# Transformer block with two attention types and a product-key expert layer

A Trainium2 kernel in Tile, and a series of changes to it. Each change is traced through the code, then its result is given.

The kernel projects 512 tokens, runs a softmax and a stick-breaking attention, normalizes, and routes each token to 16 experts per head through top-16 searches on Vector. Token blocks 0 and 1 fetch expert rows with indirect DMAs from GpSimd and accumulate them on Vector. Blocks 2 and 3 run densely: Tensor forms 128 hidden columns with `h_part`, Scalar applies Gelu, one-hot matmuls build the gate matrix, of which all but the last 16 tokens goes through `gd`, and `y_mm` accumulates the output in PSUM. Column weights `us` pass through four `w` slots of `wst`, and the first `LEAD` columns run ahead while routing is still going on. Tile supplies all waits from tile accesses; inside `tc.manual_schedule()` each engine keeps the written order, so a slot that is not free stalls everything behind it on that engine.

## The inputs

The reference program's inputs, by name, type and shape:

~~~text
x: float32 [1, 512, 1024]
w_in: float32 [1, 1024, 3072]
w_out: float32 [1, 1024, 1024]
ln1_g: float32 [1, 1024]
ln1_b: float32 [1, 1024]
peer_wq: float32 [1, 1024, 2048]
peer_sub_keys: float32 [1, 8, 2, 128, 128]
peer_u: float32 [1, 16384, 1024]
peer_v: float32 [1, 16384, 1024]
ln2_g: float32 [1, 1024]
ln2_b: float32 [1, 1024]
~~~

## The kernel

This version passes the check below.

~~~python
from contextlib import ExitStack
from itertools import cycle
import numpy as np
import concourse.bass as bass
import concourse.tile as tile
from concourse import mybir
from concourse._compat import with_exitstack
F32 = mybir.dt.float32
F32R = mybir.dt.float32r
BF16 = mybir.dt.bfloat16
I32 = mybir.dt.int32
U32 = mybir.dt.uint32
AF = mybir.ActivationFunctionType
OP = mybir.AluOpType
AX = mybir.AxisListType
PSUM = bass.MemoryType.PSUM
P = 128
S = 512
D = 1024
KD = D // P
NT = S // P
HD = 64
NH = 8
PH = 8
TOPK = 16
NSEL = PH * TOPK
ALPHA = float(np.float32(2.0 ** 0.25))
EPS = 1e-5
NEG = -1.0e30
FMIN = -3.0e38
CUTS = [16, 8, 5, 4, 3, 2, 2, 2] + [1] * 8
OFFS = [sum(CUTS[:i]) for i in range(16)]
NCAND = sum(CUTS)
def make_consts():
    half = 8
    inv_freq = (np.float32(500000.0) ** (-np.arange(half, dtype=np.float32) * np.float32(2.0) / np.float32(16))).astype(np.float32)
    ang = np.arange(S, dtype=np.float32)[:, None] * inv_freq[None, :]
    c, s_ = np.cos(ang), np.sin(ang)
    cs = np.concatenate([c, c, -s_, s_], axis=1).astype(np.float32)
    cs = np.ascontiguousarray(cs.reshape(NT, P, 32).transpose(1, 0, 2))
    t = np.arange(P)[:, None]
    s = np.arange(P)[None, :]
    blocks = []
    for delta in range(NT - 1, -1, -1):
        d = delta * P + t - s
        mult = ((d >= 0) & (d <= 128)).astype(np.float64) + ((d >= 0) & (d % 4 == 0)) + ((d >= 0) & (d % 16 == 0))
        with np.errstate(divide="ignore"):
            blocks.append(np.where(mult > 0, -np.log(mult), -NEG))
    mask_a = np.concatenate(blocks, axis=1).astype(np.float32)
    mask_b = np.where(t < s, 0.0, NEG).astype(np.float32)
    tri = np.where(t >= s, -1.0, 0.0).astype(np.float32)
    offs = np.array(OFFS, np.float32)
    doff = np.diff(np.array([0] + OFFS, np.float32))
    iota = np.arange(16, dtype=np.float32)
    small = np.concatenate([offs, doff, iota, np.arange(P, dtype=np.float32)])
    small = np.ascontiguousarray(np.broadcast_to(small[None, :], (P, 48 + P)).astype(np.float32))
    return {"c_cs": cs, "c_maska": mask_a, "c_maskb": mask_b, "c_tri": tri, "c_small": small,
            "c_ident": np.eye(P, dtype=np.float32)}
PARTS = (0,), (1, 2, 3)
SPAN = slice(0, P), slice(P, S)
ND = S - 2 * P
GRP = 16
NG32 = ND // GRP
CG = 8
TG = 4
LEAD = 30
KT = 6
MIXB = (2, 1, 2)
PRE0 = 40
HSTEP = 2
GSTEP = 24
GBUF = 3
GB1, GB2 = 5, 4
NG = 4 * P
GEND = P - 8
WBUF = 4
GST = 64
MAGIC = 12582912.0
PRE = 2 * P - 8
@with_exitstack
def build(ctx, nc, tc, a):
    def open_pool(stack, name, side, bufs=1, space=None):
        kw = {"space": space} if space is not None else {}
        return stack.enter_context(tc.tile_pool(name=name, bufs=bufs, side=side, **kw))
    const = open_pool(ctx, "const", "left")
    keep = open_pool(ctx, "keep", "left")
    ps_h = open_pool(ctx, "ps_h", "left", 2, PSUM)
    front = ctx.enter_context(ExitStack())
    ps_f = open_pool(front, "ps_f", "right", 1, PSUM)
    gat = open_pool(ctx, "gat", "right")
    rqs = ExitStack()
    rp = open_pool(rqs, "rp", "right")
    xsp = open_pool(rqs, "xsp", "right")
    wsp = open_pool(rqs, "wsp", "right")
    rq = open_pool(rqs, "rq", "right")
    wst = open_pool(ctx, "wst", "left", 2)
    qs = ExitStack()
    qkv = open_pool(qs, "qkv", "left")
    work = open_pool(qs, "work", "left", 2)
    qws = ExitStack()
    qw = open_pool(qws, "qw", "left")
    def high(pool, src, shape, nm, bufs=2):
        hi = pool.tile(shape, F32R, name=nm + "h", bufs=bufs)
        lo = pool.tile(shape, F32R, name=nm + "l", bufs=bufs)
        nc.scalar.activation(hi, src, AF.Copy)
        return hi, lo
    def low(src, parts):
        nc.vector.tensor_sub(parts[1], src, parts[0].bitcast(F32))
    def mm3(ps, ah, al, bh, bl, first, last, **kw):
        nc.tensor.matmul(ps, ah, bh, start=first, stop=False, **kw)
        nc.tensor.matmul(ps, ah, bl, start=False, stop=False, **kw)
        nc.tensor.matmul(ps, al, bh, start=False, stop=last, **kw)
    def wload(src, shape):
        w = wst.tile(shape, F32, name="w", bufs=WBUF)
        nc.sync.dma_start(w, src)
        parts = high(wsp, w, shape, "w")
        low(w, parts)
        return parts
    def bank(nm):
        return (ps_h if nm == "h" else ps_f).tile([P, 512], F32, name=nm, bufs={"h": 2, "mm": 3}.get(nm, 1))
    def half_stats(r, st, i):
        nc.vector.bn_stats(st[:, i], r[:, i * 512:(i + 1) * 512])
    def stats_tile():
        return keep.tile([P, 2, 6], F32, name="st", bufs=4)
    def stats(st):
        mv = keep.tile([P, 2], F32, name="mv", bufs=2)
        nc.vector.bn_aggr(mv, st.rearrange("p a b -> p (a b)"))
        w = keep.tile([P, 4], F32, name="lw", bufs=2)
        nc.vector.tensor_scalar_add(w[:, 0:1], mv[:, 1:2], EPS)
        nc.scalar.activation(w[:, 1:2], w[:, 0:1], AF.Ln)
        nc.scalar.activation(w[:, 2:3], w[:, 1:2], AF.Exp, scale=-0.5)
        nc.vector.tensor_mul(w[:, 3:4], w[:, 2:3], w[:, 2:3])
        nc.vector.tensor_mul(w[:, 3:4], w[:, 3:4], w[:, 0:1])
        nc.vector.tensor_scalar(w[:, 3:4], w[:, 3:4], -0.5, 1.5, op0=OP.mult, op1=OP.add)
        nc.vector.tensor_mul(w[:, 2:3], w[:, 2:3], w[:, 3:4])
        return mv, w[:, 2:3]
    def transpose4(src):
        tr = bank("tr").rearrange("p (j t) -> p j t", j=4)
        for j in range(4):
            nc.tensor.transpose(tr[:, j], src[:, j * P:(j + 1) * P], ident)
        return tr
    nc.scalar.preload_act_table_set("natural_log_exp_and_others")
    ones = const.tile([P, 1], F32, name="ones")
    nc.vector.memset(ones, 1.0)
    x2 = keep.tile([P, NT, D], F32, name="x2")
    gate0 = keep.tile([P, NSEL], F32, name="gate0")
    eidx = keep.tile([P, NSEL], I32, name="eidx")
    hg = keep.tile([P, NSEL], F32, name="hg")
    gate1 = keep.tile([P, NSEL], F32, name="gate1")
    eidx1 = keep.tile([P, NSEL], I32, name="eidx1")
    hg1 = keep.tile([P, NSEL], F32, name="hg1")
    gd = tc.dram_tile([P, P // CG, NG32 - 1, CG, GRP], F32, name="gd")
    xh = xsp.tile([P, KD, S], F32R, name="x2h")
    xl = xsp.tile([P, KD, S], F32R, name="x2l")
    x0f = xsp.tile([P, KD, P], F32, name="x0f")
    kA = qkv.tile([P, 4, S], F32, name="kA")
    kB = qkv.tile([P, 4, S], F32, name="kB")
    qA, qB = {}, {}
    v = qkv.tile([P, NT, D], F32, name="v")
    ident = const.tile([P, P], F32, name="c_ident")
    cs = const.tile([P, NT, 32], F32, name="c_cs")
    small = const.tile([P, 48 + P], F32, name="c_small")
    iota = small[:, 48:]
    def xs(tb, k):
        sl = slice(tb * P, (tb + 1) * P)
        return xh[:, k, sl], xl[:, k, sl]
    def xm(pair, k):
        return xh[:, k, SPAN[pair]], xl[:, k, SPAN[pair]]
    def um(ps, n):
        return ps.rearrange("p (b t) -> p b t", b=n)
    def load_x(pair, k):
        t = qw.tile([P, 3 * P], F32, name="xt", bufs=2)[:, :P * len(PARTS[pair])]
        nc.sync.dma_start(t, a["xT"][:, k, SPAN[pair]])
        return t
    def split_x(pair, k, t):
        h, l = xm(pair, k)
        nc.scalar.activation(h, t, AF.Copy)
        nc.vector.tensor_sub(l, t, h.bitcast(F32))
    def rotary(q, tb):
        c_ = cs[:, tb, None, :]
        t1 = qw.tile([P, NH, 16], F32, name="t1")
        t2 = qw.tile([P, NH, 16], F32, name="t2")
        nc.vector.tensor_mul(t1, q[:, :, 0:16], c_[:, :, 0:16].to_broadcast([P, NH, 16]))
        nc.vector.tensor_mul(t2[:, :, 0:8], q[:, :, 8:16], c_[:, :, 16:24].to_broadcast([P, NH, 8]))
        nc.vector.tensor_mul(t2[:, :, 8:16], q[:, :, 0:8], c_[:, :, 24:32].to_broadcast([P, NH, 8]))
        nc.vector.tensor_add(q[:, :, 0:16], t1, t2)
    def turn(q, dst):
        tr = bank("tr").rearrange("p (j t) -> p j t", j=4)
        for j in range(4):
            nc.tensor.transpose(tr[:, j], q[:, 2 * j:2 * j + 2].rearrange("p h d -> p (h d)"), ident)
        nc.scalar.activation(dst, tr, AF.Copy)
    def project_in(pair):
        tbs = PARTS[pair]
        n = len(tbs)
        for g, (kind, dst, scale) in enumerate((("rot", kA, 1.0), ("tok", 0, 1.0), ("rot", qA, -0.125), ("t", kB, 1.0),
                                                ("tok", 512, 1.0), ("t", qB, 0.125))):
            if isinstance(dst, dict):
                dst[pair] = qkv.tile([P, 4, n * P], F32, name=f"q{'AB'[dst is qB]}{pair}")
                dst = dst[pair]
            elif kind != "tok":
                dst = dst[:, :, SPAN[pair]]
            pst = None if kind == "t" and pair else [bank("mm") for _ in range(n)]
            wd, kn = (256, 4) if kind == "t" else (512, 2)
            for i in range(4):
                ch, kq = (i // 2, i % 2) if kind == "t" else (0, i)
                src = a["w_in"][g, i].rearrange("p (k c) -> p k c", k=kn)
                if g == 0:
                    w = wst.tile([P, 2, 512], F32, name="w", bufs=WBUF)
                    wh, wl = (wsp.tile([P, 2, 512], F32R, name=n_, bufs=2) for n_ in ("wh", "wl"))
                    xt = []
                    for k in range(2):
                        (nc.scalar if pair == 0 else nc.sync).dma_start(w[:, k], src[:, k])
                        xt.append(load_x(pair, 2 * kq + k))
                    for k in range(2):
                        nc.scalar.activation(wh[:, k], w[:, k], AF.Copy)
                        split_x(pair, 2 * kq + k, xt[k])
                        low(w[:, k], (wh[:, k], wl[:, k]))
                else:
                    wh, wl = wload(src, [P, kn, wd])
                if kind == "t" and pair and kq == 0:
                    pst = [bank("mm") for _ in range(2)]
                for k in range(kn):
                    kk = kn * kq + k
                    if kind == "t" and pair:
                        for j in range(2):
                            sl = slice(j * P, (j + 1) * P)
                            mm3(pst[j][:, :n * P], wh[:, k, sl], wl[:, k, sl], *xm(pair, kk), kk == 0, kk == KD - 1)
                    else:
                        for t in range(n):
                            mm3(pst[t][:, ch * wd:(ch + 1) * wd], *xs(tbs[t], kk), wh[:, k], wl[:, k], kk == 0, kk == KD - 1)
                if kind == "t" and pair and kq == 1:
                    for j in range(2):
                        nc.scalar.activation(dst[:, 2 * ch + j], pst[j][:, :n * P], AF.Copy, scale=scale)
                yield
            if pair == 0 and g == 0:
                for t, n_ in ((ident, "c_ident"), (cs, "c_cs"), (small, "c_small")):
                    nc.gpsimd.dma_start(t, a[n_])
            if kind == "tok":
                for t in range(n):
                    nc.scalar.activation(v[:, tbs[t], dst:dst + 512], pst[t], AF.Copy)
            elif kind == "rot" or pair == 0:
                for t in range(n):
                    q = qw.tile([P, NH, HD], F32, name="q", bufs=2)
                    nc.scalar.activation(q.rearrange("p h d -> p (h d)"), pst[t], AF.Copy, scale=scale)
                    if kind == "rot":
                        rotary(q, tbs[t])
                    turn(q, dst[:, :, t * P:(t + 1) * P])
    def heads_a(tb, done):
        n = (tb + 1) * P
        nm = work.tile([P, NH], F32, name="nm", bufs=3)
        z = work.tile([P, NH], F32, name="z", bufs=3)
        rz = work.tile([P, NH], F32, name="rz", bufs=3)
        po = bank("h")
        for h in range(NH):
            rows = slice((h % 2) * 64, (h % 2) * 64 + 64)
            ps = bank(next(tags))
            nc.tensor.matmul(ps[:, :n], qA[tb > 0][rows, h // 2, max(tb - 1, 0) * P:max(tb, 1) * P], kA[rows, h // 2, :n], start=True, stop=True)
            s_ = work.tile([P, 512], F32, name="su", bufs=4)
            nc.vector.tensor_tensor_reduce(s_[:, :n], ps[:, :n], maska[:, (3 - tb) * P:], 1.0, 3.0e38,
                                           op0=OP.add, op1=OP.min, accum_out=nm[:, h:h + 1])
            nc.scalar.activation(s_[:, :n], s_[:, :n], AF.Exp, bias=nm[:, h:h + 1], scale=-1.0, accum_out=z[:, h:h + 1])
            tr = ps.rearrange("p (b t) -> p b t", b=4)
            for kb in range(tb + 1):
                nc.tensor.transpose(tr[:, kb], s_[:, kb * P:(kb + 1) * P], ident)
            pT = s_.rearrange("p (b t) -> p b t", b=4)
            nc.scalar.activation(pT[:, :tb + 1], tr[:, :tb + 1], AF.Copy)
            for kb in range(tb + 1):
                nc.tensor.matmul(po[:, h * HD:(h + 1) * HD], pT[:, kb], v[:, kb, h * HD:(h + 1) * HD], start=kb == 0, stop=kb == tb)
            yield
        o = work.tile([P, 512], F32, name="o", bufs=3)
        nc.vector.reciprocal(rz, z)
        nc.vector.tensor_mul(o.rearrange("p (h d) -> p h d", h=NH), po.rearrange("p (h d) -> p h d", h=NH), rz[:, :, None].to_broadcast([P, NH, HD]))
        done.append((o, tb, 0))
    def heads_b(tb, done):
        n = (tb + 1) * P
        po = bank("h")
        for h in range(NH):
            rows = slice((h % 2) * 64, (h % 2) * 64 + 64)
            ps = bank(next(tags)).rearrange("p (b t) -> p b t", b=4)
            for kb in range(tb + 1):
                nc.tensor.matmul(ps[:, kb], kB[rows, h // 2, kb * P:(kb + 1) * P], qB[tb > 0][rows, h // 2, max(tb - 1, 0) * P:max(tb, 1) * P],
                                 start=kb == 0, stop=False, skip_group_check=True)
            nc.tensor.matmul(ps[:, tb], identb, maskb, start=False, stop=True, skip_group_check=True)
            zf = ps.rearrange("p b t -> p (b t)")[:, :n]
            u = work.tile([P, 512], F32, name="su", bufs=4)
            nc.scalar.activation(u[:, :n], zf, AF.Abs)
            nc.scalar.activation(u[:, :n], u[:, :n], AF.Exp, scale=-1.0)
            nc.scalar.activation(u[:, :n], u[:, :n], AF.Ln, bias=ones)
            nc.vector.scalar_tensor_tensor(u[:, :n], zf, 0.0, u[:, :n], op0=OP.max, op1=OP.add)
            nc.tensor.matmul(zf, tri, u[:, :n], start=False, stop=tb == 0, skip_group_check=True)
            for j in range(1, tb + 1):
                nc.tensor.matmul(zf[:, :n - j * P], mones, u[:, j * P:n], start=False, stop=j == tb, skip_group_check=True)
            at = u.rearrange("p (b t) -> p b t", b=4)
            nc.scalar.activation(u[:, :n], zf, AF.Exp)
            for kb in range(tb + 1):
                nc.tensor.matmul(po[:, h * HD:(h + 1) * HD], at[:, kb], v[:, kb, 512 + h * HD:512 + (h + 1) * HD], start=kb == 0, stop=kb == tb)
            yield
        o = work.tile([P, 512], F32, name="o", bufs=3)
        nc.scalar.activation(o, po, AF.Copy)
        done.append((o, tb, 4))
    def xcol(tb, ks):
        return x1[:, ks] if tb == 1 else xf[:, ks, (tb - 2) * P:(tb - 1) * P]
    def place(done):
        for o, tb, k0 in done:
            tr = transpose4(o)
            if tb:
                nc.scalar.activation(xcol(tb, slice(k0, k0 + 4)), tr, AF.Copy)
                continue
            nc.scalar.activation(x0(slice(k0, k0 + 4)), tr, AF.Copy)
        done.clear()
    def attend_a(tb):
        done = []
        yield from heads_a(tb, done)
        place(done)
    def attend_b(tb):
        done = []
        yield from heads_b(tb, done)
        place(done)
    def x0(ks):
        return x0f[:, ks]
    def until(main, side, ratio):
        n = 0
        for _ in main:
            n += 1
            while n >= ratio:
                n -= ratio
                next(side, None)
    def chain(*steps):
        for s_ in steps:
            yield from s_
    def run(*steps):
        ratio = steps[-1] if isinstance(steps[-1], tuple) else (1,) * len(steps)
        for _ in mix(*steps[:len(ratio)], ratio):
            pass
    def mix(*steps):
        ratio = steps[-1]
        live = [(s_, r) for s_, r in zip(steps, ratio)]
        while live:
            for s_, r in list(live):
                for _ in range(r):
                    if next(s_, s_) is s_:
                        live.remove((s_, r))
                        break
                    yield
    def head(steps, n):
        for _ in range(n):
            if next(steps, steps) is steps:
                return
            yield
    sts = {}
    top, topi = {}, {}
    def add_out(tb, c, ps):
        sl = slice(c * 512, (c + 1) * 512)
        nc.vector.scalar_tensor_tensor(x2[:, tb, sl], x2[:, tb, sl], ALPHA, ps, op0=OP.mult, op1=OP.add)
        if c == 0:
            sts[tb] = stats_tile()
        half_stats(x2[:, tb], sts[tb], c)
    def wraw(src, shape):
        w = wst.tile(shape, F32, name="w", bufs=WBUF)
        nc.sync.dma_start(w, src)
        return w
    def project_first():
        for c in range(2):
            ps = bank("h")
            for kq in range(4):
                w = wraw(a["w_out"][c, kq], [P, 2, 512])
                for k in range(2):
                    kk = 2 * kq + k
                    nc.tensor.matmul(ps, x0(kk), w[:, k], start=kk == 0, stop=kk == KD - 1)
                yield
            add_out(0, c, ps)
    wo, ln1 = {}, []
    def project_out(tb, tag):
        for c in range(2):
            ps = bank(tag)
            for kq in range(4):
                if tb == 1:
                    wo[c, kq] = wop.tile([P, 2, 512], F32, name=f"wo{c}{kq}")
                    nc.sync.dma_start(wo[c, kq], a["w_out"][c, kq])
                for k in range(2):
                    kk = 2 * kq + k
                    nc.tensor.matmul(ps, xcol(tb, kk), wo[c, kq][:, k], start=kk == 0, stop=kk == KD - 1)
                yield
            add_out(tb, c, ps)
    def normalize(tb):
        t = [] if tb == 0 else ln1
        if not t:
            for n in ("ln1_g", "ln1_b"):
                t.append(wst.tile([P, D], F32, name="w", bufs=WBUF) if tb == 0 else wop.tile([P, D], F32, name=n))
                nc.sync.dma_start(t[-1], a[n].to_broadcast([P, D]))
        r = x2[:, tb]
        mv, rs = stats(sts[tb])
        nc.vector.scalar_tensor_tensor(r, r, mv[:, 0:1], t[0], op0=OP.subtract, op1=OP.mult)
        nc.vector.scalar_tensor_tensor(r, r, rs, t[1], op0=OP.mult, op1=OP.add)
        yield
        for g in range(2):
            tr = transpose4(r[:, g * 512:(g + 1) * 512])
            ks = slice(4 * g, 4 * g + 4)
            if tb:
                nc.scalar.activation(xcol(tb, ks), tr, AF.Copy)
            else:
                nc.scalar.activation(x0(ks), tr, AF.Copy)
        yield
    def topk16(tb, i, sc):
        s2 = rq.tile([P, P], F32, name="s2", bufs=3)
        nc.vector.max(top[tb][:, i, 0:8], sc)
        nc.vector.max_index(topi[tb][:, i, 0:8], top[tb][:, i, 0:8], sc)
        nc.vector.match_replace(s2, top[tb][:, i, 0:8], sc, FMIN)
        nc.vector.max(top[tb][:, i, 8:16], s2)
        nc.vector.max_index(topi[tb][:, i, 8:16], top[tb][:, i, 8:16], s2)
    def keys(c):
        skT = wst.tile([P, 2, P], F32, name="skT", bufs=2)
        nc.sync.dma_start(skT, a["skT"][:, 2 * c:2 * c + 2])
        return skT
    def tops(tbs):
        for tb in tbs:
            p = r1 if tb == 1 else rp
            top[tb] = p.tile([P, 16, 16], F32, name=f"top{tb}")
            topi[tb] = p.tile([P, 16, 16], U32, name=f"topi{tb}")
    def query_first():
        tops((0,))
        ws = [wraw(a["peer_wq"][:, 0, kh], [P, 4, 256]) for kh in range(2)]
        for c in range(8):
            skT = keys(c)
            sc = rq.tile([P, 3, P], F32, name="sc", bufs=2)
            for j in range(2):
                sl = slice(j * P, (j + 1) * P)
                ps = bank("h")[:, :P]
                for kk in range(KD):
                    nc.tensor.matmul(ps, ws[kk // 4][:, kk % 4, sl], x0(kk), start=kk == 0, stop=kk == KD - 1)
                qT = rq.tile([P, 3 * P], F32, name="qT", bufs=2)[:, :P]
                nc.scalar.activation(qT, ps, AF.Copy)
                psc = bank("ab"[j])[:, :P]
                nc.tensor.matmul(psc, qT, skT[:, j], start=True, stop=True)
                nc.scalar.activation(sc[:, j], psc, AF.Copy)
            if c < 7:
                ws = [wraw(a["peer_wq"][:, c + 1, kh], [P, 4, 256]) for kh in range(2)]
            for j in range(2):
                topk16(0, 2 * c + j, sc[:, j])
            yield
    def query_rest():
        tbs = PARTS[1]
        n = len(tbs) * P
        tops(tbs)
        def raw(c):
            ws = []
            for kh in range(2):
                ws.append(wq.tile([P, 4, 256], F32, name="wq", bufs=4))
                nc.sync.dma_start(ws[-1], a["peer_wq"][:, c, kh])
            return ws
        ws = raw(0)
        for c in range(8):
            nxt = raw(c + 1) if c < 7 else None
            skT = keys(c)
            for j in range(2):
                sl = slice(j * P, (j + 1) * P)
                ps = bank("ab"[j])[:, :n]
                for kk in range(KD):
                    for cols, x_ in ((slice(0, P), x1), (slice(P, n), xf)):
                        nc.tensor.matmul(ps[:, cols], ws[kk // 4][:, kk % 4, sl], x_[:, kk], start=kk == 0 and x_ is x1, stop=kk == KD - 1, skip_group_check=True)
                qT = rq.tile([P, 3 * P], F32, name="qT", bufs=2)
                nc.scalar.activation(qT, ps, AF.Copy)
                psc = bank("mm")[:, :n]
                for t in range(len(tbs)):
                    sl = slice(t * P, (t + 1) * P)
                    nc.tensor.matmul(psc[:, sl], qT[:, sl], skT[:, j], start=True, stop=True)
                sc = rq.tile([P, 3, P], F32, name="sc", bufs=2)
                nc.scalar.activation(sc.rearrange("p t n -> p (t n)"), psc, AF.Copy)
                for t, tb in enumerate(tbs):
                    topk16(tb, 2 * c + j, sc[:, t])
                yield
            ws = nxt
    def route_steps(tb):
        tv = top[tb].rearrange("p (h c) k -> p h c k", c=2)
        topf = rq.tile([P, 8, 2, 16], F32, name="topf", bufs=1)
        nc.vector.tensor_copy(topf.rearrange("p h c k -> p (h c k)"), topi[tb].rearrange("p i k -> p (i k)"))
        topb = rq.tile([P, PH, 16], BF16, name="topb", bufs=1)
        nc.vector.tensor_copy(topb, topf[:, :, 1])
        cand = rq.tile([P, PH, NCAND], F32, name="cand", bufs=1)
        for i in range(8):
            c = CUTS[i]
            nc.vector.tensor_add(cand[:, :, OFFS[i]:OFFS[i] + c], tv[:, :, 1, 0:c], tv[:, :, 0, i:i + 1].to_broadcast([P, PH, c]))
        nc.vector.tensor_add(cand[:, :, OFFS[8]:NCAND], tv[:, :, 0, 8:16], tv[:, :, 1, 0:1].to_broadcast([P, PH, 8]))
        yield
        best = rq.tile([P, PH, 16], F32, name="best", bufs=1)
        posu = rq.tile([P, PH, 16], U32, name="posu", bufs=1)
        for h in range(PH):
            c2 = rq.tile([P, NCAND], F32, name="c2", bufs=2)
            nc.vector.max(best[:, h, 0:8], cand[:, h])
            nc.vector.max_index(posu[:, h, 0:8], best[:, h, 0:8], cand[:, h])
            nc.vector.match_replace(c2, best[:, h, 0:8], cand[:, h], FMIN)
            nc.vector.max(best[:, h, 8:16], c2)
            nc.vector.max_index(posu[:, h, 8:16], best[:, h, 8:16], c2)
            yield
        gt_ = (gate0, gate1)[tb].rearrange("p (h k) -> p h k", h=PH) if tb < 2 else rq.tile([P, PH, 16], F32, name="gate", bufs=1)
        nc.vector.tensor_sub(gt_, best, best[:, :, 0:1].to_broadcast([P, PH, 16]))
        nc.scalar.activation(gt_, gt_, AF.Exp)
        pos = rq.tile([P, NSEL], F32, name="pos", bufs=1)
        nc.vector.tensor_copy(pos, posu.rearrange("p h k -> p (h k)"))
        t64 = rq.tile([P, PH, 16], F32, name="t64", bufs=1)
        nc.vector.tensor_scalar_mul(t64, topf[:, :, 0], 64.0)
        d0 = rq.tile([P, PH, 16], F32, name="d0", bufs=1)
        nc.vector.tensor_copy(d0[:, :, 0:1], t64[:, :, 0:1])
        nc.vector.tensor_sub(d0[:, :, 1:16], t64[:, :, 1:16], t64[:, :, 0:15])
        nc.vector.tensor_add(d0, d0, small[:, None, 16:32].to_broadcast([P, PH, 16]))
        H2, HS = PH // 2, NSEL // 2
        yield
        big = [P, H2, 16, 16]
        i1 = rq.tile([P, NSEL], F32, name="i1", bufs=1)
        i2 = rq.tile([P, NSEL], F32, name="i2", bufs=1)
        bo = rq.tile([P, NSEL], F32, name="bo", bufs=1)
        for e in range(2):
            sl = slice(e * HS, (e + 1) * HS)
            ge = (rq if tb else wst).tile([P, HS, 16], F32, name="w", bufs=1 if tb else WBUF)
            gev = ge.rearrange("p (h k) j -> p h k j", h=H2)
            nc.vector.tensor_tensor(ge, pos[:, sl, None].to_broadcast([P, HS, 16]), small[:, None, 0:16].to_broadcast([P, HS, 16]), op=OP.is_ge)
            yield
            nc.vector.tensor_mul(gev, gev, d0[:, e * H2:(e + 1) * H2, None, :].to_broadcast(big))
            yield
            nc.vector.reduce_sum(bo[:, sl], ge, axis=AX.X)
            yield
        gz = rq.tile([P, PH], F32, name="gz", bufs=1)
        nc.vector.reduce_sum(gz, gt_, axis=AX.X)
        nc.vector.reciprocal(gz, gz)
        nc.vector.tensor_mul(gt_, gt_, gz[:, :, None].to_broadcast([P, PH, 16]))
        nc.vector.tensor_sub(bo, bo, pos)
        nc.vector.tensor_scalar(i1, bo, 1.0 / 64.0, MAGIC, op0=OP.mult, op1=OP.add)
        nc.vector.tensor_scalar(i1, i1, MAGIC, None, op0=OP.subtract)
        nc.vector.scalar_tensor_tensor(bo, i1, 64.0, bo, op0=OP.mult, op1=OP.subtract)
        for e in range(2):
            sl = slice(e * HS, (e + 1) * HS)
            eq = rq.tile([P, HS, 16], BF16, name="eq", bufs=1)
            nc.vector.tensor_tensor(eq, bo[:, sl, None].to_broadcast([P, HS, 16]), small[:, None, 32:48].to_broadcast([P, HS, 16]), op=OP.is_equal)
            yield
            eqv = eq.rearrange("p (h k) j -> p h k j", h=H2)
            nc.vector.tensor_mul(eqv, eqv, topb[:, e * H2:(e + 1) * H2, None, :].to_broadcast(big))
            yield
            for w_ in (8, 4, 2):
                nc.vector.tensor_add(eq[:, :, :w_], eq[:, :, :w_], eq[:, :, w_:2 * w_])
            nc.vector.tensor_add(i2[:, sl], eq[:, :, 0], eq[:, :, 1])
            yield
        if tb < 2:
            nc.vector.scalar_tensor_tensor((eidx, eidx1)[tb], i1, float(P), i2, op0=OP.mult, op1=OP.add)
            return
        tr = bank("tr").rearrange("p (j t) -> p j t", j=4)
        for j, s_ in enumerate((i1, i2, gt_.rearrange("p h k -> p (h k)"))):
            nc.tensor.transpose(tr[:, j], s_, ident)
        s1 = rp.tile([P, P], BF16, name="s1", bufs=2)
        sg = rp.tile([P, 2, P], F32, name="sg", bufs=2)
        nc.scalar.activation(s1, tr[:, 0], AF.Copy)
        nc.scalar.activation(sg, tr[:, 1:3], AF.Copy)
        gate[tb] = s1, sg
        yield
    def load_x2():
        for tb in range(NT):
            for _ in range(4):
                yield
            nc.sync.dma_start(x2[:, tb], a["x"][tb * P:(tb + 1) * P])
    gus = {}
    yg = []
    g2 = []
    sets = (eidx, gate0, hg), (eidx1, gate1, hg1)
    def gather(n):
        tb, kind, j = n // (2 * P), n // P % 2, n % P
        u = gat.tile([P, D], F32, name="g", bufs=GB1) if not g2 or n % (GB1 + GB2) < GB1 else g2[0].tile([P, D], F32, name="g2", bufs=GB2)
        nc.gpsimd.indirect_dma_start(out=u, out_offset=None, in_=a["peer_v" if kind else "peer_u"],
                                     in_offset=bass.IndirectOffsetOnAxis(ap=sets[tb][0][:, j:j + 1], axis=0))
        return u
    def gather_use(n, u):
        tb, kind, j = n // (2 * P), n // P % 2, n % P
        _, gate_, hs = sets[tb]
        x = x2[:, tb]
        if kind == 0:
            nc.vector.scalar_tensor_tensor(u, u, 1.0, x, op0=OP.mult, op1=OP.mult, accum_out=hs[:, j:j + 1])
            if j == P - 1:
                nc.scalar.activation(hs, hs, AF.Gelu)
                nc.vector.tensor_mul(hs, hs, gate_)
                nc.vector.tensor_scalar_mul(x, x, ALPHA)
        elif j == 1:
            nc.vector.tensor_scalar_mul(yg[0], u, hs[:, j:j + 1])
        else:
            acc = (x, yg[0])[j % 2]
            nc.vector.scalar_tensor_tensor(acc, u, hs[:, j:j + 1], acc, op0=OP.mult, op1=OP.add)
        if kind and j == P - 1:
            nc.vector.tensor_add(x, x, yg[0])
    done = issued = 0
    limit = 0
    def gathers(n):
        nonlocal done, issued
        while done < n:
            ahead_ = GB1 + GB2 if g2 else GB1
            while issued < min(done + ahead_ - 1, limit):
                gus[issued] = gather(issued)
                issued += 1
            gather_use(done, gus.pop(done))
            done += 1
            yield
    run(project_in(0), load_x2())
    def wcl(name, shape):
        t = work.tile(shape, F32, name=name, bufs=1)
        nc.gpsimd.dma_start(t, a[name])
        return t
    maska = wcl("c_maska", [P, NT * P])
    tri = wcl("c_tri", [P, P])
    maskbf = work.tile([P, 512], F32, name="su", bufs=4)[:, :P]
    nc.gpsimd.dma_start(maskbf, a["c_maskb"])
    identb = work.tile([P, P], BF16, name="identb", bufs=1)
    nc.vector.tensor_copy(identb, ident)
    maskb = work.tile([P, P], BF16, name="maskb", bufs=1)
    nc.vector.tensor_copy(maskb, maskbf)
    mones = work.tile([P, P], F32, name="mones", bufs=1)
    nc.vector.memset(mones, -1.0)
    us, usp, gls, vs, vsp, acts, gts, gate = {}, {}, {}, {}, {}, {}, {}, {}
    steps = [(tb, t) for tb in (2, 3) for t in range(0, P, TG)]
    NS = len(steps)
    hot1, hot, hot2, gps, stages = {}, {}, {}, {}, {}
    def one_hot_b(s):
        if s < NS:
            tb, t = steps[s]
            hot1[s] = gb.tile([P, P, TG], BF16, name="o1b", bufs=GBUF)
            nc.vector.tensor_tensor(hot1[s], gate[tb][0][:, None, t:t + TG].to_broadcast([P, P, TG]), iob, op=OP.is_equal)
    def one_hot_2(s):
        if s < NS:
            tb, t = steps[s]
            hot2[s] = gb.tile([P, TG, P], F32, name="o2")
            nc.vector.tensor_tensor(hot2[s], gate[tb][1][:, 0, t:t + TG, None].to_broadcast([P, TG, P]),
                                    iota[:, None, :].to_broadcast([P, TG, P]), op=OP.is_equal)
    def gated(s):
        if s < NS:
            tb, t = steps[s]
            o1b = hot1.pop(s)
            hot[s] = gb.tile([P, TG, P], F32, name="o1", bufs=GBUF)
            for j in range(TG):
                nc.scalar.activation(hot[s][:, j], o1b[:, :, j], AF.Copy, scale=gate[tb][1][:, 1, t + j:t + j + 1])
    def g_mm(s):
        o1, o2 = hot.pop(s), hot2.pop(s)
        gps[s] = bank(("a", "b", "mm", "mm", "mm")[s % 5])
        for j in range(TG):
            nc.tensor.matmul(gps[s][:, j * P:(j + 1) * P], o2[:, j], o1[:, j], start=True, stop=True)
    def g_out(s):
        gi, t0 = s * TG // GRP, s * TG % GRP
        if t0 == 0:
            stages[0] = stg.tile([P, P, GRP], F32, name="stage") if gi < NG32 - 1 else glast
        nc.scalar.activation(stages[0][:, :, t0:t0 + TG], gps.pop(s).rearrange("p (j i) -> p i j", j=TG), AF.Copy)
        if t0 + TG == GRP and gi < NG32 - 1:
            for i in range(0, P, GST):
                nc.sync.dma_start(gd[:, i // CG:(i + GST) // CG, gi], stages[0][:, i:i + GST].rearrange("p (g c) t -> p g c t", c=CG))
    def load_u(c):
        if c < P:
            us[c] = wst.tile([P, KD, P], F32, name="w", bufs=WBUF)
            nc.sync.dma_start(us[c], a["uT"][c])
    def gelu(c, ps):
        if c % 2 == 0:
            gls[c // 2] = up.tile([P, 2, ND], F32, name="gl", bufs=LEAD // 2 + 2)
        nc.scalar.activation(gls[c // 2][:, c % 2], ps[:, :ND], AF.Gelu)
    hps = {}
    def h_part(c, k0, k1):
        if k0 == 0:
            hps[c] = ps_h.tile([P, 512], F32, name="h", bufs=2)
        for k in range(k0, k1):
            nc.tensor.matmul(hps[c][:, :ND], us[c][:, k], xf[:, k], start=k == 0, stop=k == KD - 1)
        if k1 == KD:
            del us[c]
    def h_mm(c):
        if c < P:
            h_part(c, 0, KD)
            gelu(c, hps.pop(c))
    ahead = iter([(c, k) for c in range(LEAD) for k in range(KD)])
    def run_ahead(n):
        out = None
        for _ in range(n):
            nxt_ = next(ahead, None)
            if nxt_ is None:
                break
            c, k = nxt_
            if c == k == 0:
                for i in range(3):
                    load_u(i)
            if k == 0:
                load_u(c + 3)
                if c and c - 1 in hps:
                    out = c - 1
            h_part(c, k, k + 1)
        if out is not None:
            gelu(out, hps.pop(out))
    def whole_ahead():
        for _ in range(2):
            run_ahead(KD)
            yield
    tags = cycle("ab")
    proj = project_in(1)
    run(attend_a(0))
    until(attend_b(0), proj, 4)
    run(project_first())
    until(normalize(0), proj, 1)
    until(query_first(), proj, 8)
    until(route_steps(0), proj, 3)
    rest = []
    limit = PRE0
    run(gathers(PRE0), proj, chain(*(heads_a(tb, rest) for tb in (1, 2, 3))), MIXB)
    qws.close()
    rqs.close()
    xf = open_pool(ctx, "xfp", "right").tile([P, KD, 2 * P], F32, name="xf")
    g2.append(open_pool(ctx, "g2", "right"))
    yg.append(g2[0].tile([P, D], F32, name="yg"))
    r1 = open_pool(ctx, "r1", "right")
    rp = open_pool(rqs, "rp", "right")
    wqs = ExitStack()
    x1 = open_pool(wqs, "x1p", "right").tile([P, KD, P], F32, name="x1")
    wos = ExitStack()
    wop = open_pool(wos, "wop", "right")
    limit = 2 * P
    gs = gathers(2 * P)
    place(rest)
    tags = cycle(("a", "b", "mm", "mm"))
    run(attend_b(1), head(gs, 28), (1, 4))
    run(attend_b(2), chain(project_out(1, "mm"), normalize(1)), head(gs, 32), (1, 1, 4))
    run(attend_b(3), chain(project_out(2, "mm"), normalize(2)), head(gs, 32), (1, 1, 4))
    run(project_out(3, "mm"), head(gs, 16), (1, 2))
    run(normalize(3))
    qs.close()
    wos.close()
    up = open_pool(ctx, "up", "left")
    rq = open_pool(wqs, "rq", "right")
    wq = open_pool(wqs, "wq", "right")
    until(query_rest(), mix(whole_ahead(), head(gs, 46), (1, 10)), 0.4)
    wqs.close()
    glast = open_pool(ctx, "gls", "left").tile([P, P, GRP], F32, name="glast")
    gtp = open_pool(ctx, "gtp", "left", 2)
    stg = open_pool(rqs, "stg", "right", 2)
    rq = open_pool(rqs, "rq", "right")
    gb = open_pool(rqs, "gb", "right", 2)
    iob = gb.tile([P, P, TG], BF16, name="iob", bufs=1)
    nc.vector.tensor_copy(iob, iota[:, :, None].to_broadcast([P, P, TG]))
    def load_g(c):
        if c < P and c % CG == 0:
            gts[c // CG] = gtp.tile([P, NG32 - 1, CG, GRP], F32, name="gt")
            nc.sync.dma_start(gts[c // CG], gd[:, c // CG])
    def load_v(c):
        if c >= P:
            return
        vs[c] = vp.tile([P, D], F32, name="v", bufs=4)
        nc.sync.dma_start(vs[c], a["peer_v"][c * P:(c + 1) * P])
    with tc.manual_schedule():
        for i, _ in enumerate(route_steps(2)):
            if i % 3 == 0:
                run_ahead(KD)
        one_hot_b(0)
        one_hot_b(1)
        gated(0)
        one_hot_2(0)
        third = route_steps(3)
        for s in range(NS):
            one_hot_b(s + 2)
            gated(s + 1)
            one_hot_2(s + 1)
            if next(third, third) is third or s > NS - GSTEP:
                for _ in head(gs, 1):
                    pass
            g_mm(s)
            if s:
                g_out(s - 1)
            run_ahead(HSTEP + (s % 4 == 0))
        g_out(NS - 1)
        rqs.close()
        vp = open_pool(ctx, "vp", "left", 2)
        rq = open_pool(ctx, "rq", "right")
        load_v(0)
        load_g(0)
        for n in range(1, 4):
            load_v(n)
        def split_v(c, part=3):
            if c < P:
                if part & 1:
                    k = c % 3 if c >= P - 9 else 0
                    if k:
                        pool, nm, n = ((gat, "g", GB1), (g2[0], "g2", GB2))[k - 1]
                        vsp[c] = [pool.tile([P, D], F32R, name=nm, bufs=n) for _ in range(2)]
                    else:
                        vsp[c] = [vp.tile([P, D], F32R, name="v" + s_, bufs=3) for s_ in "hl"]
                    nc.scalar.activation(vsp[c][0], vs[c], AF.Copy)
                if part & 2:
                    low(vs.pop(c), vsp[c])
        for c, k in ahead:
            if k == 0:
                load_u(c + 3)
            h_part(c, k, KD)
            if c - 1 in hps:
                gelu(c - 1, hps.pop(c - 1))
            for _ in range(KD - 1 - k):
                next(ahead)
            for _ in head(gs, 3):
                pass
        gelu(LEAD - 1, hps.pop(LEAD - 1))
        late = route_steps(1)
        for _ in head(late, 15):
            pass
        split_v(0)
        front.close()
        ps_y = open_pool(ctx, "ps_y", "right", 1, PSUM)
        yps = [[ps_y.tile([P, 512], F32, name=f"y{t}{h}") for h in range(2)] for t in range(2)]
        def act_prep(c, n, part=3):
            if part & 1:
                gl = gls[c // 2][:, c % 2:c % 2 + n]
                g4 = gl.rearrange("p n (a b) -> p n a b", b=GRP)
                nc.vector.tensor_mul(g4[:, :, :-1], g4[:, :, :-1], gts[c // CG][:, :, c % CG:c % CG + n].rearrange("p a n b -> p n a b"))
                nc.vector.tensor_mul(gl[:, :, ND - GRP:], gl[:, :, ND - GRP:], glast[:, c:c + n])
                if c >= P - 12:
                    ah, al = (up.tile([P, 2, ND], F32R, name="gl", bufs=LEAD // 2 + 2) for _ in range(2))
                else:
                    hl = vp.tile([P, 2, 2 * ND], F32R, name="a", bufs=2)
                    ah, al = hl[:, :, :ND], hl[:, :, ND:]
                nc.scalar.activation(ah, gl, AF.Copy)
                for i in range(n):
                    acts[c + i] = ah[:, i], al[:, i]
                pre_a[c] = ah, al, gl
            if part & 2:
                ah, al, gl = pre_a.pop(c)
                nc.vector.tensor_sub(al, gl, ah.bitcast(F32))
        def y_mm(t, c, halves=(0, 1)):
            ah, al = (x_[:, t * P:(t + 1) * P] for x_ in acts[c])
            vh, vl = vsp[c]
            terms = (ah, vh), (ah, vl), (al, vh)
            for n, (s_, w_) in enumerate(terms):
                for hf in halves:
                    nc.tensor.matmul(yps[t][hf], s_, w_[:, hf * 512:(hf + 1) * 512],
                                     start=c == 0 and n == 0, stop=c == P - 1 and n == len(terms) - 1)
        def final(tb):
            sls = [slice(hf * 512, (hf + 1) * 512) for hf in range(2)]
            st = stats_tile()
            if tb < 2:
                y = x2[:, tb]
                for hf in range(2):
                    half_stats(y, st, hf)
                yield
            else:
                y = wst.tile([P, D], F32, name="w", bufs=WBUF)
                for hf, sl in enumerate(sls):
                    nc.vector.scalar_tensor_tensor(y[:, sl], x2[:, tb, sl], ALPHA, yps[tb - 2][hf], op0=OP.mult, op1=OP.add)
                    half_stats(y, st, hf)
                    yield
            mv, rs = stats(st)
            yield
            for sl in sls:
                nc.vector.scalar_tensor_tensor(y[:, sl], y[:, sl], mv[:, 0:1], ln2[0][:, sl], op0=OP.subtract, op1=OP.mult)
                nc.vector.scalar_tensor_tensor(y[:, sl], y[:, sl], rs, ln2[1][:, sl], op0=OP.mult, op1=OP.add)
                (nc.gpsimd if tb < 2 else nc.sync).dma_start(a["out"][tb * P:(tb + 1) * P, sl], y[:, sl])
                yield
        pre_a = {}
        act_prep(0, 2)
        todo2 = iter(())
        def spent(b, e):
            return 0.16 * (e - b) + 0.84 * max(0, min(e, P - LEAD) - b)
        pre = done
        nxt = {"v": 1, "a": 2, "l": 4}
        def upto(kind, last, use):
            now = list(range(nxt[kind], min(last, P - 1) + 1))
            nxt[kind] += len(now)
            for c in now:
                use(c)
            return now
        def upto_a(last):
            now = []
            while nxt["a"] <= min(last, P - 1):
                c = nxt["a"]
                n = 2
                nxt["a"] += n
                act_prep(c, n, 1)
                now.append((c, n))
            return now
        def split_all(c):
            ext = max(0, c - (P - 11))
            nv = upto("v", min(c + 5, c + 1 + (c > P - LEAD) + ext), lambda k: split_v(k, 1))
            na = upto_a(c + 1 + max(0, ext - 1))
            for k in nv:
                split_v(k, 2)
            for k in na:
                act_prep(*k, 2)
        for c in range(P - KT):
            split_all(c)
            goal = min(NG, pre - (-(NG - pre) * spent(0, c) // spent(0, GEND)))
            if limit < NG:
                next(late, None)
                if next(late, late) is late:
                    limit = NG
            goal = min(goal, limit)
            if done < goal:
                for _ in gathers(int(goal)):
                    pass
                if done == NG:
                    todo2 = chain(todo2, final(1))
            next(todo2, None)
            h_mm(c + LEAD)
            for t in range(2):
                y_mm(t, c)
            load_u(c + LEAD + 3)
            load_g(c + 4)
            upto("l", nxt["v"] + 2, load_v)
            if c == P - LEAD:
                nc.scalar.preload_act_table_set("natural_log_exp_and_others")
                todo2 = final(0)
                ln2 = []
                for n in ("ln2_g", "ln2_b"):
                    ln2.append(wst.tile([P, D], F32, name="w", bufs=WBUF))
                    nc.sync.dma_start(ln2[-1], a[n].to_broadcast([P, D]))
        upto("l", P, load_v)
        for c in range(P - KT, P):
            split_all(c)
        run(todo2)
        for t in range(2):
            for hfs in ((0, 1),) if t == 0 else ((0,), (1,)):
                for c in range(P - KT, P):
                    y_mm(t, c, hfs)
            run(final(t + 2))
def by_tile(w, g):
    if g in (3, 4):
        return w.reshape(2, 4, P, 2, 256).transpose(3, 0, 2, 1, 4).reshape(4, P, 1024)
    return w.reshape(4, 2, P, 512).transpose(0, 2, 1, 3).reshape(4, P, 1024)
def layout(inputs):
    f = {k: np.asarray(v) for k, v in inputs.items()}
    x = f["x"].reshape(S, D)
    arr = {
        "x": x,
        "xT": x.T.reshape(KD, P, S).transpose(1, 0, 2),
        "w_in": np.stack([by_tile(f["w_in"].reshape(D, 6, 512)[:, g], g) for g in (1, 2, 0, 4, 5, 3)]),
        "w_out": f["w_out"].reshape(4, 2, P, 2, 512).transpose(3, 0, 2, 1, 4),
        "peer_wq": f["peer_wq"].reshape(2, 4, P, 8, 256).transpose(2, 3, 0, 1, 4),
        "skT": f["peer_sub_keys"].reshape(16, P, P).transpose(2, 0, 1),
        "peer_u": f["peer_u"].reshape(P * P, D),
        "peer_v": f["peer_v"].reshape(P * P, D),
        "uT": f["peer_u"].reshape(P, P, KD, P).transpose(0, 3, 2, 1),
    }
    for n in ("ln1_g", "ln1_b", "ln2_g", "ln2_b"):
        arr[n] = f[n].reshape(1, D)
    arr.update(make_consts())
    return {k: np.ascontiguousarray(v) for k, v in arr.items()}
def kernel(**inputs):
    import concourse.bacc as bacc
    from concourse.bass_utils import run_bass_kernel_spmd
    nc = bacc.Bacc("TRN2", target_bir_lowering=False, num_devices=1)
    arrays = layout(inputs)
    aps = {n: nc.dram_tensor(n, v.shape, mybir.dt.from_np(v.dtype), kind="ExternalInput").ap() for n, v in arrays.items()}
    aps["out"] = nc.dram_tensor("out", (S, D), F32, kind="ExternalOutput").ap()
    with tile.TileContext(nc) as tc:
        build(nc, tc, aps)
    r = run_bass_kernel_spmd(nc, [arrays], core_ids=[0])
    return r.results[0]["out"].reshape(1, S, D)
~~~

## The check

Each version is built for the chip and then run in the instruction-level simulator with its race detector on. The run must end, and the outputs must be finite and agree with the reference within bounds. A version can fail by a data race (a PSUM bank conflict among them), a semaphore race, a deadlock, NaN or inf, wrong values, a read of memory that it has not written, or a refusal by the build. The simulator fills memory that was never written with NaN and refuses most reads of bytes that still belong to an earlier tile. Tile gives a tile its slot at its first write; tiles of one tag take their slots in the order in which the code first writes them, while other ready work may be reordered; a deadlock over slots is found when the kernel is built.

## Change 1, to the kernel above

~~~diff
--- before.py
+++ after.py
@@ -511,7 +511,7 @@
         bo = rq.tile([P, NSEL], F32, name="bo", bufs=1)
         for e in range(2):
             sl = slice(e * HS, (e + 1) * HS)
-            ge = (rq if tb else wst).tile([P, HS, 16], F32, name="w", bufs=1 if tb else WBUF)
+            ge = wst.tile([P, HS, 16], F32, name="w", bufs=WBUF)
             gev = ge.rearrange("p (h k) j -> p h k j", h=H2)
             nc.vector.tensor_tensor(ge, pos[:, sl, None].to_broadcast([P, HS, 16]), small[:, None, 0:16].to_broadcast([P, HS, 16]), op=OP.is_ge)
             yield
@@ -640,7 +640,7 @@
     def g_out(s):
         gi, t0 = s * TG // GRP, s * TG % GRP
         if t0 == 0:
-            stages[0] = stg.tile([P, P, GRP], F32, name="stage") if gi < NG32 - 1 else glast
+            stages[0] = gb.tile([P, P, GRP], F32, name="stage") if gi < NG32 - 1 else glast
         nc.scalar.activation(stages[0][:, :, t0:t0 + TG], gps.pop(s).rearrange("p (j i) -> p i j", j=TG), AF.Copy)
         if t0 + TG == GRP and gi < NG32 - 1:
             for i in range(0, P, GST):
~~~

The change takes `ge` from the `wst` tag `w` for every token block instead of from `rq` for blocks 1 to 3, and takes the `stage` tiles from `gb` instead of `stg`. Two things are to be checked: whether each `ge` finds a `w` slot free without waiting on work ordered behind it, and whether `stage` in `gb` keeps two slots until its stores to `gd` have read them.

`whole_ahead` runs two columns and the `route_steps(2)` loop eight, all whole. Each `ge` of block 2 is written between two columns, with three `us` tiles in `w`, and `reduce_sum` releases it before the next `load_u`. `route_steps(3)` writes `ge` at s = 10 and s = 13. By s = 10, 23 steps have run: `us` 12 to 15 fill the slots, and column 12 lacks only k = 7, the first step of that iteration's `run_ahead`. By s = 13, 30 have run, and that iteration's two steps end column 13. `g_mm(10)` and `g_mm(13)` use one-hots written before `ge`, so Tensor gets there. `route_steps(1)` finds `us` 30 to 32 and one free slot.

`gb` is opened with two buffers, so `stage` has two 8 KiB slots, each held until both its 64-column stores have read it. The tile begun at s = 13 reuses the one stored at s = 8, ahead of `load_u(16)`, which waits on sync from s = 10 for `reduce_sum` at s = 12. No circle arises.

Verdict: it passes the check.

Result: the version passed the check.

## Change 2, to the kernel above

~~~diff
--- before.py
+++ after.py
@@ -63,11 +63,11 @@
 NG32 = ND // GRP
 CG = 8
 TG = 4
-LEAD = 30
+LEAD = 34
 KT = 6
 MIXB = (2, 1, 2)
 PRE0 = 40
-HSTEP = 2
+HSTEP = 3
 GSTEP = 24
 GBUF = 3
 GB1, GB2 = 5, 4
@@ -511,7 +511,7 @@
         bo = rq.tile([P, NSEL], F32, name="bo", bufs=1)
         for e in range(2):
             sl = slice(e * HS, (e + 1) * HS)
-            ge = (rq if tb else wst).tile([P, HS, 16], F32, name="w", bufs=1 if tb else WBUF)
+            ge = wst.tile([P, HS, 16], F32, name="w", bufs=WBUF)
             gev = ge.rearrange("p (h k) j -> p h k j", h=H2)
             nc.vector.tensor_tensor(ge, pos[:, sl, None].to_broadcast([P, HS, 16]), small[:, None, 0:16].to_broadcast([P, HS, 16]), op=OP.is_ge)
             yield
@@ -713,9 +713,9 @@
     gs = gathers(2 * P)
     place(rest)
     tags = cycle(("a", "b", "mm", "mm"))
-    run(attend_b(1), head(gs, 28), (1, 4))
-    run(attend_b(2), chain(project_out(1, "mm"), normalize(1)), head(gs, 32), (1, 1, 4))
-    run(attend_b(3), chain(project_out(2, "mm"), normalize(2)), head(gs, 32), (1, 1, 4))
+    run(attend_b(1), head(gs, 24), (1, 3))
+    run(attend_b(2), chain(project_out(1, "mm"), normalize(1)), head(gs, 28), (1, 1, 3))
+    run(attend_b(3), chain(project_out(2, "mm"), normalize(2)), head(gs, 28), (1, 1, 3))
     run(project_out(3, "mm"), head(gs, 16), (1, 2))
     run(normalize(3))
     qs.close()
@@ -760,7 +760,7 @@
             g_mm(s)
             if s:
                 g_out(s - 1)
-            run_ahead(HSTEP + (s % 4 == 0))
+            run_ahead(HSTEP - (s % 2))
         g_out(NS - 1)
         rqs.close()
         vp = open_pool(ctx, "vp", "left", 2)
~~~

The change raises `LEAD` to 34, runs more `h_part` steps per `run_ahead`, draws fewer gathers beside attention, and takes every `ge` from the `wst` tag `w`. Two things are to be checked: whether the 19 `gl` slots fit SBUF beside every pool open with `up`, and whether each `ge` gets a `w` slot without waiting on an `h_part` that waits on it.

`bufs=LEAD // 2 + 2` gives 19 slots of 2 KiB. When the last `rq` opens, `const` and `keep` hold 21 KiB, `wst` 18, `up` 38, `gls` 8, `gtp` 15, `vp` 48, `gat` 20, `xfp` 8, `g2` 20 and `r1` 2: about 198 of the 208 KiB that the Trainium skill's SBUF page calls usable. `rq` without its 4 KiB `ge` needs 9.3, so the pools fit.

Ten columns precede the one-hot loop, and `HSTEP - (s % 2)` adds 3 and 2 steps in turn, 25 by s = 10. Column 13 has only k = 0 done, and `us` 13 to 16 hold all four `w` slots. At s = 10 the first `ge` of `route_steps(3)` blocks Vector until step (13, 7) releases one. Tensor runs k = 1 to 3 at s = 10 and k = 4, 5 at s = 11. Then `g_mm(12)` needs `one_hot_2(12)`, written at s = 11 behind `ge`, and k = 6, 7 stand behind `g_mm(12)`. Vector waits for Tensor and Tensor for Vector. The `gather_use` reads behind `ge` never release their `g` tiles either, so the gathers stall too.

Verdict: it deadlocks.

Result: the version deadlocked.

~~~text
DeadlockException: Deadlock detected!
Tile g_5589 (needed by I-5592, InstDMACopy from kernel.py::566) is waiting for a slot of tag 'g' (without tag= or offset=, a tile's tag is its name) of pool 'gat' (bufs=5); all of that tag's slots are held by g_4590, g_4595, g_4645, g_5542, g_5564.
Tile w_5249 (needed by I-5250, InstTensorTensor from kernel.py::516) is waiting for a slot of tag 'w' (without tag= or offset=, a tile's tag is its name) of pool 'wst' (bufs=4); all of that tag's slots are held by w_4991, w_5069, w_5148, w_5231.
If the tiles on a line above must be live at the same time, raise bufs= for their tag or give some of them another tag.
  line 944, in kernel: with tile.TileContext(nc) as tc:
~~~

## Change 3, to the kernel above

~~~diff
--- before.py
+++ after.py
@@ -805,20 +805,19 @@
                 g4 = gl.rearrange("p n (a b) -> p n a b", b=GRP)
                 nc.vector.tensor_mul(g4[:, :, :-1], g4[:, :, :-1], gts[c // CG][:, :, c % CG:c % CG + n].rearrange("p a n b -> p n a b"))
                 nc.vector.tensor_mul(gl[:, :, ND - GRP:], gl[:, :, ND - GRP:], glast[:, c:c + n])
-                if c >= P - 12:
-                    ah, al = (up.tile([P, 2, ND], F32R, name="gl", bufs=LEAD // 2 + 2) for _ in range(2))
+                if n == 1:
+                    hl = up.tile([P, 1, 2 * ND], F32R, name="gl", bufs=LEAD // 2 + 2)
                 else:
                     hl = vp.tile([P, 2, 2 * ND], F32R, name="a", bufs=2)
-                    ah, al = hl[:, :, :ND], hl[:, :, ND:]
-                nc.scalar.activation(ah, gl, AF.Copy)
+                nc.scalar.activation(hl[:, :, :ND], gl, AF.Copy)
                 for i in range(n):
-                    acts[c + i] = ah[:, i], al[:, i]
-                pre_a[c] = ah, al, gl
+                    acts[c + i] = hl[:, i]
+                pre_a[c] = hl, gl
             if part & 2:
-                ah, al, gl = pre_a.pop(c)
-                nc.vector.tensor_sub(al, gl, ah.bitcast(F32))
+                hl, gl = pre_a.pop(c)
+                nc.vector.tensor_sub(hl[:, :, ND:], gl, hl[:, :, :ND].bitcast(F32))
         def y_mm(t, c, halves=(0, 1)):
-            ah, al = (x_[:, t * P:(t + 1) * P] for x_ in acts[c])
+            ah, al = (acts[c][:, b_ + t * P:b_ + (t + 1) * P] for b_ in (0, ND))
             vh, vl = vsp[c]
             terms = (ah, vh), (ah, vl), (al, vh)
             for n, (s_, w_) in enumerate(terms):
~~~

The change keeps both halves of a split activation in one tile `hl`, from `vp` tag `a` for pairs and from `up` tag `gl` only for single columns. Two things are to be checked: whether the slices at 0 and `ND` give `y_mm` the same high and low operands, and whether two `a` slots suffice for all pairs that `split_all` prepares before their `y_mm` reads.

`hl` is `[P, 2, 2 * ND]` with `ND` = 256. The Copy fills 0 to 255 of each column and `tensor_sub` fills 256 to 511. `y_mm` slices at `b_ + t * P`: high parts at 0 and 128, low parts at 256 and 384 for t = 0 and 1. The operands are unchanged.

`upto_a` keeps `n = 2`, so `n == 1` never holds and every pair takes one of two `a` slots. Up to c = 118 only the next pair is prepared. Then `ext` widens the lead: pair 120 comes at c = 119, pair 122 at c = 120, and pair 124 at c = 121, in the slot that `y_mm(1, 121)` releases. The next loop calls only `split_all`. At c = 122 `upto_a(127)` prepares pair 126 while pairs 122 and 124 hold both slots, so Scalar's Copy waits for `y_mm(1, 123)`.

The closing loops issue t = 0 through c = 127 before any t = 1. `y_mm(0, 126)` needs that Copy, and matmuls start in program order by the Trainium skill's TensorE page. So `y_mm(1, 123)` stands behind it, and Scalar and Tensor wait for each other.

Verdict: it deadlocks.

Result: the version deadlocked.

~~~text
DeadlockException: Deadlock detected!
Tile a_11964 (needed by I-11965, InstActivation from kernel.py::812) is waiting for a slot of tag 'a' (without tag= or offset=, a tile's tag is its name) of pool 'vp' (bufs=2); all of that tag's slots are held by a_11913, a_11940.
If the tiles on a line above must be live at the same time, raise bufs= for their tag or give some of them another tag.
  line 943, in kernel: with tile.TileContext(nc) as tc:
~~~

## Change 4, to the kernel above

~~~diff
--- before.py
+++ after.py
@@ -760,7 +760,7 @@
             g_mm(s)
             if s:
                 g_out(s - 1)
-            run_ahead(HSTEP + (s % 4 == 0))
+            run_ahead(HSTEP - (s % 4 == 3))
         g_out(NS - 1)
         rqs.close()
         vp = open_pool(ctx, "vp", "left", 2)
~~~

The change lowers the `run_ahead` count in the one-hot loop from three, two, two, two per four steps to two, two, two, one. Two things are to be checked: whether the later `for c, k in ahead` loop resumes with the right `us` and `hps` entries for every remaining column, and whether the additional `head(gs, 3)` calls there keep `done`, `issued` and `limit` consistent.

Ten columns, 80 steps, precede the one-hot loop: two in `whole_ahead` and eight beside `route_steps(2)`. Sixteen rounds of 2 + 2 + 2 + 1 add 112, so 192 steps complete columns 0 to 23. `for c, k in ahead` therefore resumes at (24, 0). `us` 24 to 26 were loaded at the starts of columns 21 to 23, and `load_u(27)` takes the fourth `w` slot. `hps[23]` is still pending, so `gelu(23)` pops it before column 25 reuses its `h` slot. Seven `next(ahead)` calls skip the k values that `h_part(c, k, KD)` covered, and column 29 is popped after the loop.

Gather uses number 40, then 28 + 32 + 32 + 16 beside attention, no more than 38 beside `query_rest`, and 41 for s = 23 to 63. Six columns with `head(gs, 3)` add 18, which keeps `done` within 245. `issued` never passes `min(done + ahead_ - 1, limit)` with `limit` 256, so no gather reads `eidx1` before `route_steps(1)` writes it. `pre = done` is taken after the loop, so `goal` starts from the real count.

Verdict: it passes the check.

Result: the version passed the check.

## Change 5, to the kernel above

~~~diff
--- before.py
+++ after.py
@@ -760,7 +760,7 @@
             g_mm(s)
             if s:
                 g_out(s - 1)
-            run_ahead(HSTEP + (s % 4 == 0))
+            run_ahead(HSTEP - (s % 2))
         g_out(NS - 1)
         rqs.close()
         vp = open_pool(ctx, "vp", "left", 2)
~~~

The change makes `run_ahead` in the one-hot loop alternate between two and one `h_part` steps, leaving more columns to the `for c, k in ahead` loop. Two things are to be checked: whether the gathers stay in order if `gs` reaches `2 * P` inside that loop, and whether each `hps` bank still passes through `gelu` exactly once before its `h` slot is reused.

`gathers` issues by `issued`, consumes by `done`, and keys `gus` with the same number, so use order equals issue order in every loop. Before the `ahead` loop there are 40 uses, 108 beside attention, no more than 38 beside `query_rest`, and 41 for s = 23 to 63. The one-hot loop now runs 32 rounds of three steps, 96, on top of 80. That is 176 steps, 22 columns, so eight columns remain and `head(gs, 3)` adds 24. The sum is within 251, so `gs` does not reach `2 * P` there. With `limit` 256 no index from `eidx1` is used until `late` ends in the main loop.

A `run_ahead` of one or two steps starts no more than one column. At k = 0 of column c it sets `out` to c - 1, and `gelu` pops that entry at the end of the call, before column c + 1 asks for an `h` slot. The later loop starts at (22, 0) with `hps[21]` pending, tests `c - 1 in hps`, and pops one entry per column. `gelu(LEAD - 1, ...)` takes column 29. Two `h` slots suffice.

Verdict: it passes the check.

Result: the version passed the check.

## Change 6, on top of change 5

~~~diff
--- before.py
+++ after.py
@@ -511,7 +511,7 @@
         bo = rq.tile([P, NSEL], F32, name="bo", bufs=1)
         for e in range(2):
             sl = slice(e * HS, (e + 1) * HS)
-            ge = (rq if tb else wst).tile([P, HS, 16], F32, name="w", bufs=1 if tb else WBUF)
+            ge = wst.tile([P, HS, 16], F32, name="w", bufs=WBUF)
             gev = ge.rearrange("p (h k) j -> p h k j", h=H2)
             nc.vector.tensor_tensor(ge, pos[:, sl, None].to_broadcast([P, HS, 16]), small[:, None, 0:16].to_broadcast([P, HS, 16]), op=OP.is_ge)
             yield
~~~

The change takes `ge` in `route_steps` from the `wst` tag `w` for every token block, where blocks 1 to 3 used a single `rq` slot. Two things are to be checked: whether each `ge` of `route_steps(3)` obtains a slot while `us` tiles are partly consumed between `run_ahead` calls, and whether those of `route_steps(2)` release theirs before the next `load_u` needs one.

Ten columns precede the one-hot loop, and `HSTEP - (s % 2)` gives 2 and 1 steps in turn, as in the version it starts from. `route_steps(3)` writes `ge` on its 11th and 14th calls, at s = 10 and s = 13. At s = 10, 15 steps have run, and the missing (11, 7) is the next one. At s = 13, 20 have run: column 12 has k = 0 to 3, and `us` 12 to 15 hold all four `w` slots. Vector stops at `is_ge` until (12, 7) releases one. Tensor issues k = 4 at s = 13 and k = 5, 6 at s = 14. Next comes `g_mm(15)`, whose `one_hot_2(15)` is written at s = 14, behind `ge`. By the Trainium skill's PSUM page Vector's queue is strict FIFO and matmuls keep program order, so (12, 7) behind `g_mm(15)` never runs. The circle is closed.

In `route_steps(2)` whole columns run between steps. Each `ge` finds three `us` tiles, and `reduce_sum` releases it before the next `load_u`. From s = 23 on `gather_use` also stands behind the stuck `ge`, so the `g` and `g2` tiles stay held and a later gather waits.

Verdict: it deadlocks.

Result: the version deadlocked.

~~~text
DeadlockException: Deadlock detected!
Tile g2_5610 (needed by I-5613, InstDMACopy from kernel.py::566) is waiting for a slot of tag 'g2' (without tag= or offset=, a tile's tag is its name) of pool 'g2' (bufs=4); all of that tag's slots are held by g2_4650, g2_4655, g2_4705, g2_4710.
Tile w_5350 (needed by I-5351, InstTensorTensor from kernel.py::516) is waiting for a slot of tag 'w' (without tag= or offset=, a tile's tag is its name) of pool 'wst' (bufs=4); all of that tag's slots are held by w_4991, w_5051, w_5174, w_5299.
If the tiles on a line above must be live at the same time, raise bufs= for their tag or give some of them another tag.
  line 944, in kernel: with tile.TileContext(nc) as tc:
~~~

## Change 7, on top of change 1

~~~diff
--- before.py
+++ after.py
@@ -63,11 +63,11 @@
 NG32 = ND // GRP
 CG = 8
 TG = 4
-LEAD = 30
+LEAD = 32
 KT = 6
 MIXB = (2, 1, 2)
 PRE0 = 40
-HSTEP = 2
+HSTEP = 3
 GSTEP = 24
 GBUF = 3
 GB1, GB2 = 5, 4
@@ -713,9 +713,9 @@
     gs = gathers(2 * P)
     place(rest)
     tags = cycle(("a", "b", "mm", "mm"))
-    run(attend_b(1), head(gs, 28), (1, 4))
-    run(attend_b(2), chain(project_out(1, "mm"), normalize(1)), head(gs, 32), (1, 1, 4))
-    run(attend_b(3), chain(project_out(2, "mm"), normalize(2)), head(gs, 32), (1, 1, 4))
+    run(attend_b(1), head(gs, 24), (1, 3))
+    run(attend_b(2), chain(project_out(1, "mm"), normalize(1)), head(gs, 28), (1, 1, 3))
+    run(attend_b(3), chain(project_out(2, "mm"), normalize(2)), head(gs, 28), (1, 1, 3))
     run(project_out(3, "mm"), head(gs, 16), (1, 2))
     run(normalize(3))
     qs.close()
@@ -760,15 +760,14 @@
             g_mm(s)
             if s:
                 g_out(s - 1)
-            run_ahead(HSTEP + (s % 4 == 0))
+            run_ahead(HSTEP - (s % 4 == 3))
         g_out(NS - 1)
         rqs.close()
         vp = open_pool(ctx, "vp", "left", 2)
         rq = open_pool(ctx, "rq", "right")
-        load_v(0)
+        for n in range(4):
+            load_v(n)
         load_g(0)
-        for n in range(1, 4):
-            load_v(n)
         def split_v(c, part=3):
             if c < P:
                 if part & 1:
@@ -792,9 +791,6 @@
             for _ in head(gs, 3):
                 pass
         gelu(LEAD - 1, hps.pop(LEAD - 1))
-        late = route_steps(1)
-        for _ in head(late, 15):
-            pass
         split_v(0)
         front.close()
         ps_y = open_pool(ctx, "ps_y", "right", 1, PSUM)
@@ -805,20 +801,19 @@
                 g4 = gl.rearrange("p n (a b) -> p n a b", b=GRP)
                 nc.vector.tensor_mul(g4[:, :, :-1], g4[:, :, :-1], gts[c // CG][:, :, c % CG:c % CG + n].rearrange("p a n b -> p n a b"))
                 nc.vector.tensor_mul(gl[:, :, ND - GRP:], gl[:, :, ND - GRP:], glast[:, c:c + n])
-                if c >= P - 12:
-                    ah, al = (up.tile([P, 2, ND], F32R, name="gl", bufs=LEAD // 2 + 2) for _ in range(2))
+                if n == 1:
+                    hl = up.tile([P, 1, 2 * ND], F32R, name="gl", bufs=LEAD // 2 + 2)
                 else:
                     hl = vp.tile([P, 2, 2 * ND], F32R, name="a", bufs=2)
-                    ah, al = hl[:, :, :ND], hl[:, :, ND:]
-                nc.scalar.activation(ah, gl, AF.Copy)
+                nc.scalar.activation(hl[:, :, :ND], gl, AF.Copy)
                 for i in range(n):
-                    acts[c + i] = ah[:, i], al[:, i]
-                pre_a[c] = ah, al, gl
+                    acts[c + i] = hl[:, i]
+                pre_a[c] = hl, gl
             if part & 2:
-                ah, al, gl = pre_a.pop(c)
-                nc.vector.tensor_sub(al, gl, ah.bitcast(F32))
+                hl, gl = pre_a.pop(c)
+                nc.vector.tensor_sub(hl[:, :, ND:], gl, hl[:, :, :ND].bitcast(F32))
         def y_mm(t, c, halves=(0, 1)):
-            ah, al = (x_[:, t * P:(t + 1) * P] for x_ in acts[c])
+            ah, al = (acts[c][:, b_ + t * P:b_ + (t + 1) * P] for b_ in (0, ND))
             vh, vl = vsp[c]
             terms = (ah, vh), (ah, vl), (al, vh)
             for n, (s_, w_) in enumerate(terms):
@@ -848,6 +843,7 @@
                 yield
         pre_a = {}
         act_prep(0, 2)
+        late = route_steps(1)
         todo2 = iter(())
         def spent(b, e):
             return 0.16 * (e - b) + 0.84 * max(0, min(e, P - LEAD) - b)
@@ -863,7 +859,7 @@
             now = []
             while nxt["a"] <= min(last, P - 1):
                 c = nxt["a"]
-                n = 2
+                n = 2 if c < P - 12 else 1
                 nxt["a"] += n
                 act_prep(c, n, 1)
                 now.append((c, n))
~~~

The change sets `LEAD` to 32, speeds up `run_ahead`, thins the attention-phase gathers, starts `route_steps(1)` in the main loop, and prepares the last twelve activations singly in `hl` tiles of tag `gl`. Two things are to be checked: whether the `gl` slots cover the `gls` and `hl` tiles live together, and whether `ge` and `us` share the `w` slots without a circular wait.

`LEAD // 2 + 2` is 18 slots, and an `hl` of `[P, 1, 2 * ND]` is 2 KiB like a `gls` pair. While columns are still being produced, at most 16 pairs are live. The last pair is first written at c = 94, the first single `hl` at c = 115. From there six pairs, columns 116 to 127, and twelve `hl` tiles make 18, so none waits for a `y_mm`. Pairs up to 114 run one ahead in the two `a` slots.

The one-hot loop runs 3, 3, 3, 2 steps after ten whole columns. At s = 10, 28 have run, and `us` 13 to 16 hold `w`. `ge` needs (13, 7): three steps follow at s = 10 and that one comes first at s = 11, behind `g_mm(11)`, whose `one_hot_2(11)` precedes `ge`. At s = 13, 36 have run; (14, 7) comes first at s = 14, behind `g_mm(14)`, whose one-hot also precedes `ge`. Tensor reaches both. `late` writes its `ge` tiles at c = 5 and c = 6, each beside three `us` tiles, and ends at c = 11, before `limit = NG`.

Verdict: it passes the check.

Result: the version passed the check.
